# A change to a kernel

A Trainium2 kernel in Tile for eight cores. Each change is traced through the code before it is run; then its result is given, and at the end why.

## The inputs

From the reference program:

~~~python
D_MODEL = 1024
BATCH = 1
SEQ = 2048
DEPTH = 1
CHUNK = 64
N_META = 16
D_CONV = D_MODEL // 2
N_SB_HEADS = 8
SB_HEAD_DIM = 64
D_SB = N_SB_HEADS * SB_HEAD_DIM
D_MIX = D_CONV + D_SB
CONV_WIDTH = 31
Q_BLOCK = 128
D_IN_PROJ = 3 * D_CONV + 4 * D_SB
RMS_EPS = 1e-6
LN_EPS = 1e-5
kernel_name = "hymba_conformer_stickbreaking_trunk"
_drawn_inputs = setup_float32
def setup_float32(seed: int = 0) -> dict:
    key = jax.random.key(0)
    ks = jax.random.split(key, 12)
    f32 = jnp.float32
    nrm = lambda k, shape, s: jax.random.normal(k, shape, f32) * s
    return {
        "x": nrm(ks[0], (BATCH, SEQ, D_MODEL), 1.0),
        "meta_tokens": nrm(ks[1], (N_META, D_MODEL), 1.0),
        "pre_norm_g": 1.0 + nrm(ks[2], (DEPTH, D_MODEL), 0.02),
        "post_norm_g": 1.0 + nrm(ks[3], (DEPTH, D_MODEL), 0.02),
        "w_in": nrm(ks[4], (DEPTH, D_MODEL, D_IN_PROJ), D_MODEL ** -0.5),
        "conv_w": nrm(ks[5], (DEPTH, CONV_WIDTH, D_CONV), CONV_WIDTH ** -0.5),
        "conv_b": nrm(ks[6], (DEPTH, D_CONV), 0.02),
        "conv_ln_g": 1.0 + nrm(ks[7], (DEPTH, D_CONV), 0.02),
        "conv_ln_b": nrm(ks[8], (DEPTH, D_CONV), 0.02),
        "w_pw2": nrm(ks[9], (DEPTH, D_CONV, D_CONV), D_CONV ** -0.5),
        "b_pw2": nrm(ks[10], (DEPTH, D_CONV), 0.02),
        "w_out": nrm(ks[11], (DEPTH, D_MIX, D_MODEL), D_MIX ** -0.5),
    }
def setup_float32(seed=0):
    import zlib
    import numpy as np
    out = dict(_drawn_inputs(seed))
    spreads = {}
    factors = {'post_norm_g': 4.248,
     'conv_b': 3.023,
     'conv_ln_g': 4.783,
     'conv_ln_b': 5.923,
     'b_pw2': 3.341}
    for name, (base, spread) in spreads.items():
        noise = np.random.default_rng([zlib.crc32(name.encode()), seed]).standard_normal(out[name].shape)
        drawn = base * np.exp(spread * noise) if base else spread * noise
        out[name] = __import__('jax').numpy.asarray(drawn.astype(out[name].dtype))
    for name, factor in factors.items():
        out[name] = (out[name] * factor).astype(out[name].dtype)
    return out
def setup_inputs():
    return {k: jnp.asarray(v).astype(jnp.bfloat16) for k, v in setup_float32(0).items()}
~~~

## The kernel

This version passes the check below.

~~~python
import ml_dtypes
import numpy as np
import concourse.bass as bass
from concourse import mybir
DT = mybir.dt
ALU = mybir.AluOpType
AF = mybir.ActivationFunctionType
BF = DT.bfloat16
F32 = DT.float32
GROUPS = [list(range(8))]
NB = 16
A_BLKS = 8
B1 = 4
B2 = 3
KPAD = 128
def input_shard_spec():
    return {}
def _bf(a):
    return np.asarray(a, dtype=np.float32).astype(ml_dtypes.bfloat16)
def _consts():
    ident = np.eye(128, dtype=np.float32)
    q = np.arange(128)[:, None]
    k = np.arange(128)[None, :]
    neg = np.where(k < q, 0.0, -30000.0).astype(np.float32)
    m32 = (np.arange(128)[:, None] % 32 == np.arange(32)[None, :]).astype(np.float32)
    ones = np.full((128, 128), 1.0 / 512.0, np.float32)
    cst = np.concatenate([ident, neg, m32, ones], axis=1)
    sel = np.zeros((8, 76, 76), np.float32)
    for r in range(8):
        sel[r] = np.eye(76)
        if r == 0:
            sel[r, 0:30, 0:30] = 0
            for j in range(16):
                sel[r, 60 + j, 14 + j] = 1.0
    return _bf(cst), _bf(sel.reshape(8 * 76, 76))
def kernel(tc, ins, outs):
    nc = tc.nc
    out = outs[0]
    out2 = out[0]
    x = ins["x"][0]
    w_in = ins["w_in"][0]
    cst_np, sel_np = _consts()
    cst_d = nc.inline_tensor(cst_np, name="cst_tab")
    sel_d = nc.inline_tensor(sel_np, name="sel_tab")
    pid = nc.sync.partition_id()
    pidv = nc.vector.partition_id()
    pida = nc.scalar.partition_id()
    from contextlib import ExitStack
    es = ExitStack()
    P1 = es.enter_context(tc.tile_pool(name="const", bufs=1))
    W3 = es.enter_context(tc.tile_pool(name="work", bufs=3))
    W2 = es.enter_context(tc.tile_pool(name="work2", bufs=2))
    PZ = es.enter_context(tc.tile_pool(name="pz", bufs=2, space=bass.MemoryType.PSUM))
    PT = es.enter_context(tc.tile_pool(name="pt", bufs=2, space=bass.MemoryType.PSUM))
    PM = es.enter_context(tc.tile_pool(name="pm", bufs=3, space=bass.MemoryType.PSUM))
    PO = es.enter_context(tc.tile_pool(name="po", bufs=1, space=bass.MemoryType.PSUM))
    ET = mybir.EngineType
    es.enter_context(tc.manual_schedule(engines={ET.PE, ET.Activation, ET.DVE}))
    es.enter_context(nc.allow_non_contiguous_dma(reason="small strided loads"))
    def t1(shape, dt, name, tag=None):
        return P1.tile(shape, dt, name=name, tag=tag or name)
    def after(d, first):
        tc.add_manual_dep(d.ins, first.ins.name, mybir.DependencyInfo(mybir.DependencyClass.Sync, mybir.DependencyReason.DATA), reason="dma order")
    umT = t1([128, 8, 128], BF, "umT")
    nc.gpsimd.memset(umT[:], 0.0)
    warm = t1([1, 8], F32, "warm")
    nc.vector.memset(warm[:], 0.0)
    nc.scalar.activation(out=warm[:], in_=warm[:], func=AF.Sigmoid)
    xo = t1([128, 2, 1024], BF, "xo")
    hm = t1([76, 1024], BF, "hm", "T3")
    xv = x.rearrange("(b r p) d -> p r b d", b=2, r=8, p=128)
    nc.sync.dma_start(out=xo[:, 0, :], in_=xv[:, bass.ds(pid, 1), 0, :].rearrange("p r d -> p (r d)"))
    nc.sync.dma_start(out=xo[:, 1, :], in_=xv[:, bass.ds(pid, 1), 1, :].rearrange("p r d -> p (r d)"))
    nc.sync.dma_start(out=hm[0:30, :], in_=x[bass.ds((pid * 128 + 2018) % 2048, 30), :])
    nc.sync.dma_start(out=hm[30:60, :], in_=x[bass.ds(pid * 128 + 994, 30), :])
    cst = t1([128, 416], BF, "cst")
    nc.scalar.dma_start(out=cst[:], in_=cst_d[:, :])
    ident = cst[:, 0:128]
    negm = cst[:, 128:256]
    m32 = cst[:, 256:288]
    ones = cst[:, 288:416]
    vrow = t1([24, 128], BF, "vrow")
    nc.scalar.dma_start(out=vrow[0:8, :], in_=ins["pre_norm_g"][0].rearrange("(a p) -> a p", p=128))
    nc.gpsimd.dma_start(out=hm[60:76, :], in_=ins["meta_tokens"][:, :])
    for j, nm in enumerate(("conv_b", "conv_ln_g", "conv_ln_b", "b_pw2")):
        nc.gpsimd.dma_start(out=vrow[8 + 4 * j:12 + 4 * j, :], in_=ins[nm][0].rearrange("(a p) -> a p", p=128))
    wnat = t1([31, 512], BF, "wnat")
    nc.gpsimd.dma_start(out=wnat[:], in_=ins["conv_w"][0])
    wglu = t1([128, 8, 1536], BF, "wglu", "G")
    wv_ = w_in.rearrange("(k p) n -> p k n", p=128)
    wqkvg = t1([128, 8, 256], BF, "wqkvg")
    for j in range(4):
        q, i = (nc.sync, pid) if j < 2 else (nc.scalar, pida)
        q.dma_start(out=wqkvg[:, :, 64 * j:64 * j + 64], in_=wv_[:, :, bass.ds(i * 64 + 1536 + 512 * j, 64)])
    sel = t1([76, 76], BF, "sel")
    nc.sync.dma_start(out=sel[:], in_=sel_d[bass.ds(pid * 76, 76), :])
    nc.sync.dma_start(out=wglu[:, :, 512:768], in_=wv_[:, :, 512:768])
    wpw2 = t1([128, 4, 512], BF, "wpw2")
    pgb = t1([128, 1024], BF, "pgb")
    pgb2 = t1([128, 512], BF, "pgb2")
    xrB = t1([128, 2, 512], BF, "xrB")
    xrC = t1([128, 1024], BF, "xrC")
    def late_loads(first):
        after(nc.sync.dma_start(out=wpw2[:], in_=ins["w_pw2"][0].rearrange("(k p) n -> p k n", p=128)), first)
        after(nc.sync.dma_start(out=pgb[:], in_=ins["post_norm_g"][0:1, :].to_broadcast([128, 1024])), first)
        for h in range(2):
            after(nc.sync.dma_start(out=pgb2[64 * h:64 * h + 64, :], in_=ins["post_norm_g"][0:1, 512 * h:512 * h + 512].to_broadcast([64, 512])), first)
        for b in range(NB - A_BLKS):
            for h in range(2):
                p, c = 64 * h + 16 * (b % 4), b // 4
                after(nc.sync.dma_start(out=xrB[p:p + 16, c, :], in_=x[bass.ds(pid * 16 + 128 * (A_BLKS + b), 16), 512 * h:512 * h + 512]), first)
        after(nc.sync.dma_start(out=xrC[:], in_=x[128 * 15:2048, :]), first)
    vec = t1([128, 24], F32, "vec")
    g8 = t1([128, 8], F32, "g8")
    convb, lng, lnb, bpw = (vec[:, 8 + 4 * j:12 + 4 * j] for j in range(4))
    vps = PM.tile([128, 8], BF, name="vps", tag="m")
    nc.tensor.transpose(vps[:, :], vrow[0:8, :], ident[0:8, 0:8])
    nc.scalar.activation(out=g8[:], in_=vps[:], func=AF.Copy, scale=32.0)
    mhalf = t1([128, 4], F32, "mhalf")
    nc.gpsimd.memset(mhalf[:], -0.5)
    ss = t1([128, 5], F32, "ss")
    rs = t1([128, 3], F32, "rs")
    un = t1([128, 2, 1024], BF, "un", "T1")
    junkh = t1([128, 1024], BF, "junkh", "T5")
    def rstd(c, m, s2=None):
        a2 = 1024e-6 if s2 is None else ss[0:m, s2:s2 + 1]
        nc.vector.tensor_scalar(out=rs[0:m, c:c + 1], in0=ss[0:m, c:c + 1], scalar1=a2, scalar2=None if s2 is None else 1024e-6, op0=ALU.add, **({} if s2 is None else {"op1": ALU.add}))
        return nc.gpsimd.tensor_tensor(out=rs[0:m, c:c + 1], in0=rs[0:m, c:c + 1], in1=mhalf[0:m, 0:1], op=ALU.pow)
    uh = t1([76, 1024], BF, "uh", "T4")
    for b in range(2):
        nc.scalar.activation(out=un[:, b, 0:512], in_=xo[:, b, 0:512], func=AF.Square, accum_out=ss[:, b:b + 1])
        nc.vector.scalar_tensor_tensor(out=un[:, b, 512:1024], in0=xo[:, b, 512:1024], scalar=1.0, in1=xo[:, b, 512:1024], op0=ALU.mult, op1=ALU.mult, accum_out=ss[:, 3 + b:4 + b])
        rstd(b, 128, 3 + b)
    nc.scalar.activation(out=junkh[0:76, :], in_=hm[:], func=AF.Square, accum_out=ss[0:76, 2:3])
    nc.vector.tensor_scalar(out=un[:, 0, :], in0=xo[:, 0, :], scalar1=rs[:, 0:1], scalar2=None, op0=ALU.mult)
    nc.vector.tensor_scalar(out=un[:, 1, :], in0=xo[:, 1, :], scalar1=rs[:, 1:2], scalar2=None, op0=ALU.mult)
    rs_done = rstd(2, 76)
    def late_pool(inst):
        after(inst, rs_done)
    uT = t1([128, 2, 8, 128], BF, "uT")
    uall = [t1([128, 8, 1024], BF, f"uall{b}") for b in range(2)]
    uT_done, uT_act = {}, {}
    def norm_t(b):
        pt = PT.tile([128, 8, 128], BF, name="pt", tag="pt")
        pt2 = PM.tile([128, 8, 128], BF, name="pt2", tag="m")
        for k in range(8):
            nc.tensor.transpose((pt if k < 5 else pt2)[:, k, :], un[:, b, 128 * k:128 * k + 128], ident)
        uT_done[b] = nc.vector.tensor_tensor(out=uT[:, b, 0:5, :], in0=pt[:, 0:5, :], in1=g8[:, 0:5].unsqueeze(2).to_broadcast([128, 5, 128]), op=ALU.mult)
        for k in range(5, 8):
            uT_act[b] = nc.scalar.activation(out=uT[:, b, k, :], in_=pt2[:, k, :], func=AF.Copy, scale=g8[:, k:k + 1])
    def gather_u(b):
        with tc.collective(replica_groups=GROUPS, shared_outs=[uall[b][:]], sems=1, stream=f"u{b}") as cc:
            inc = cc.remote_dma_broadcast_einops(uall[b][:], uT[:, b, :, :].rearrange("p k t -> p (k t)"), remote_sem=cc.sems[0], repeat="R p f -> S p R f")
            cc.wait_inc(cc.sems[0], inc, acquire=[uall[b][:]])
    def load_glu(lo, hi, *firsts):
        d = nc.sync.dma_start(out=wglu[:, :, lo:hi], in_=wv_[:, :, lo:hi])
        for f in firsts:
            after(d, f)
        return d
    norm_t(0)
    gather_u(0)
    nc.vector.tensor_scalar(out=uh[:], in0=hm[:], scalar1=rs[0:76, 2:3], scalar2=None, op0=ALU.mult)
    norm_t(1)
    load_b = load_glu(768, 1024, uT_done[0], uT_act[0])
    load_glu(0, 512, uT_done[0], uT_act[0])
    mark = nc.gpsimd.memset(uall[1][0:1, 0, 0:8], 0.0)
    after(mark, load_b)
    gather_u(1)
    uav = [uall[b][:].rearrange("p r (k t) -> p r k t", k=8) for b in range(2)]
    def pe_warm(n):
        wm = PZ.tile([128, 512], F32, name="wm", tag="z")
        for _ in range(n):
            nc.tensor.matmul(wm[:, 0:256], ident, cst[:, 0:256], start=True, stop=True)
    pe_warm(6)
    ph = PM.tile([128, 8, 60], F32, name="ph", tag="m")
    pm = PM.tile([128, 8, 16], F32, name="pm", tag="m")
    for k in range(8):
        nc.tensor.matmul(ph[:, k, :], uh[:, 128 * k:128 * k + 128], sel[:, 0:60], start=True, stop=True)
        nc.tensor.matmul(pm[:, k, :], uh[:, 128 * k:128 * k + 128], sel[:, 60:76], start=True, stop=True)
    uhT = t1([128, 8, 60], BF, "uhT")
    nc.vector.tensor_tensor(out=uhT[:], in0=ph[:], in1=g8[:].unsqueeze(2).to_broadcast([128, 8, 60]), op=ALU.mult)
    nc.vector.tensor_tensor(out=umT[:, :, 112:128], in0=pm[:], in1=g8[:].unsqueeze(2).to_broadcast([128, 8, 16]), op=ALU.mult)
    xs = t1([128, 4, 2, 160], BF, "xs")
    late_pool(nc.gpsimd.memset(xs[:, :, :, 158:160], 0.0))
    sgb = t1([128, 4, 2, 158], BF, "sgb")
    X = t1([128, 4, 1280], BF, "X", "X")
    def glu_mm(half, cb):
        pg = PM.tile([128, 2, 158], F32, name="pg", tag="m")
        ws = [wglu[:, k, half + 128 * cb: half + 128 * cb + 128] for k in range(8)]
        for k in range(8):
            nc.tensor.matmul(pg[:, :, 30:158], ws[k], uT[:, :, k, :], start=(k == 0), stop=False, skip_group_check=True)
            if k == 4:
                yield pg
        for k in range(8):
            nc.tensor.matmul(pg[:, :, 0:30], ws[k], uhT[:, k, :].rearrange("p (s t) -> p s t", s=2), start=False, stop=(k == 7), skip_group_check=True)
    def glu_b():
        for cb in range(4):
            for pg in glu_mm(512, cb):
                pass
            nc.scalar.activation(out=sgb[:, cb, :, :], in_=pg[:], func=AF.Sigmoid)
            yield
    def glu_a():
        pg = None
        for cb in range(5):
            if cb:
                last = nc.vector.tensor_tensor(out=xs[:, cb - 1, :, 0:158], in0=pg[:], in1=sgb[:, cb - 1, :, :], op=ALU.mult)
            if cb < 4:
                for pg in glu_mm(0, cb):
                    yield
                yield
        xf = xs[:].rearrange("p c s t -> p (c s t)")
        for r in range(4):
            for g in range(4):
                q = nc.gpsimd if g == 0 or (g == 1 and r < 2) else nc.sync
                q.dma_start(out=X[32 * r:32 * r + 32, g, 0:1276], in_=xf[32 * g:32 * g + 32, r:r + 1276])
        late_loads(last)
        yield
    GB = glu_b()
    next(GB)
    wrep = t1([31, 16, 4, 32], BF, "wrep", "T2")
    late_pool(nc.gpsimd.tensor_copy(wrep[:], wnat[:].rearrange("p (g c) -> p g c", c=32).unsqueeze(2).to_broadcast([31, 16, 4, 32])))
    wps = PM.tile([128, 16, 32], F32, name="wps", tag="m")
    for g in range(16):
        nc.tensor.matmul(wps[:, g, :], wrep[:, g, :, :].rearrange("p f c -> p (f c)"), ident[0:31, 0:32], start=True, stop=True)
    wsel = t1([128, 16, 8], BF, "wsel")
    for r in range(4):
        nc.vector.tensor_copy(wsel[32 * r:32 * r + 32, :, :], wps[32 * r:32 * r + 32, :, :].rearrange("p g (d f) -> p g d f", f=4)[:, :, :, r])
    WD = t1([128, 128, 32], BF, "WD", "WD")
    for c in range(4):
        nc.gpsimd.tensor_tensor(out=WD[:, 32 * c:32 * c + 32, :], in0=wsel[:].rearrange("p g d -> p (g d)")[:, 32 * c:32 * c + 32].unsqueeze(2).to_broadcast([128, 32, 32]),
                                in1=m32.unsqueeze(1).to_broadcast([128, 32, 32]), op=ALU.mult)
    vps2 = PM.tile([128, 24], BF, name="vps2", tag="m")
    nc.tensor.transpose(vps2[:, :], vrow[:], ident[0:24, 0:24])
    nc.scalar.copy(vec[:, 8:24], vps2[:, 8:24])
    qk = t1([128, 2048], BF, "qk")
    kT = t1([128, KPAD + 2048], BF, "kT")
    after(nc.gpsimd.memset(kT[64:128, :], 0.0), uT_done[1])
    vv = t1([128, 17, 64], BF, "vv")
    gs = t1([128, 16, 64], BF, "gs")
    next(GB)
    pkm = PM.tile([128, 16], F32, name="pkm", tag="m")
    for k in range(8):
        nc.tensor.matmul(pkm[0:64, :], wqkvg[:, k, 64:128], umT[:, k, 112:128], start=(k == 0), stop=(k == 7))
    nc.vector.tensor_copy(kT[0:64, 112:128], pkm[0:64, :])
    pvm = PM.tile([128, 64], F32, name="pvm", tag="m")
    for k in range(8):
        nc.tensor.matmul(pvm[:], umT[:, k, :], wqkvg[:, k, 128:192], start=(k == 0), stop=(k == 7))
    nc.vector.tensor_copy(vv[:, 0, :], pvm[:])
    proj_done = {}
    def proj(j):
        b, r0 = j // 2, 4 * (j % 2)
        pq = PM.tile([128, 512], F32, name="pq", tag="m")
        for k in range(8):
            nc.tensor.matmul(pq[:], wqkvg[:, k, 0:128], uav[b][:, r0:r0 + 4, k, :], start=(k == 0), stop=(k == 7))
            if k % 2 == 1:
                yield
        nc.scalar.copy(kT[0:64, KPAD + 512 * j:KPAD + 512 * j + 512], pq[64:128, :])
        proj_done[j] = nc.scalar.copy(qk[:, 512 * j:512 * j + 512], pq[:])
        pv = PM.tile([128, 4, 128], F32, name="pv", tag="m")
        for i in range(4):
            for k in range(8):
                nc.tensor.matmul(pv[:, i, :], uav[b][:, r0 + i, k, :], wqkvg[:, k, 128:256], start=(k == 0), stop=(k == 7))
            yield
        nc.scalar.copy(vv[:, 1 + 4 * j:5 + 4 * j, :], pv[:, :, 0:64])
        sg = W2.tile([128, 4, 64], F32, name="sg")
        nc.scalar.activation(out=sg[:], in_=pv[:, :, 64:128], func=AF.Sigmoid)
        nc.vector.tensor_tensor(out=gs[:, 4 * j:4 * j + 4, :], in0=pv[:, :, 64:128], in1=sg[:], op=ALU.mult)
        yield
    NA = 3
    abufs = []
    for i in range(NA):
        ab = t1([128, KPAD + 2048], BF, f"ab{i}")
        late_pool(nc.gpsimd.memset(ab[:, 0:112], 0.0))
        abufs.append(ab)
    PB = [t1([128, 2072], F32, f"PB{i}") for i in range(2)]
    for pb_ in PB:
        late_pool(nc.gpsimd.memset(pb_[:, 2064:2065], 1.0))
    sA = t1([64, 8, 128], BF, "sA")
    sB1 = t1([64, 8, B1 * 16], BF, "sB1")
    sB2 = t1([64, 8, 64], BF, "sB2")
    late_pool(nc.gpsimd.memset(sB2[:], 0.0))
    fold = t1([128, 2, 64], F32, "fold")
    for h in range(2):
        late_pool(nc.gpsimd.tensor_tensor(out=fold[:, h, :], in0=ident[:, 0:64], in1=ident[:, 64:128], op=ALU.add))
    sC = t1([64, 128], BF, "sC")
    gsT = t1([64, 3, 128], BF, "gsT")
    rA = t1([128, 4, 128], BF, "rA")
    rB1 = t1([128, 4, B1 * 16], BF, "rB1")
    rB2 = t1([128, 4, 64], BF, "rB2")
    rC = t1([128, 4, 128], BF, "rC")
    def chunks(i):
        n = i + 1
        res = []
        while n > 0:
            if n > 4:
                c = 4
            elif n == 4:
                c = 2
            else:
                c = n
            res.append(c)
            n -= c
        return res
    class Chunk:
        pass
    seq = []
    for i in range(NB):
        hi = KPAD + 128 * (i + 1)
        cl = chunks(i)
        done = 0
        for ci, n in enumerate(cl):
            c = Chunk()
            c.i, c.first, c.last, c.hi = i, ci == 0, ci == len(cl) - 1, hi
            c.lo_b = hi - 128 * n
            c.lo = c.lo_b - 16 if c.last else c.lo_b
            c.w = c.hi - c.lo
            c.base = KPAD + 128 * (i + 1) - 2064
            c.b0 = c.lo_b // 128 - (1 if c.last else 0)
            c.nb = n + (1 if c.last else 0)
            c.j0, done = done, done + c.nb
            seq.append(c)
            hi = c.lo_b
    ob = PO.tile([128, 512], F32, name="ob")
    oblk = [ob[:, 64 * i:64 * i + 64] for i in range(2)]
    TB = {A_BLKS + B1 - 1: 0, A_BLKS + B1 + B2 - 1: 1, NB - 1: 2}
    oT = {i: ob[0:64, 128 + 128 * n:256 + 128 * n] for i, n in TB.items()}
    def st_z(c):
        z = PZ.tile([128, 512], F32, name="z", tag="z")
        nc.tensor.matmul(z[:, 0:c.w], qk[:, 128 * c.i:128 * c.i + 128], kT[:, c.lo:c.hi], start=True, stop=not c.first, skip_group_check=True)
        if c.first:
            nc.tensor.matmul(z[:, c.w - 128:c.w], ident, negm, start=False, stop=True, skip_group_check=True)
        c.s = W3.tile([128, 512], F32, name="s")
        nc.scalar.activation(out=c.s[:, 0:c.w], in_=z[:, 0:c.w], func=AF.Sigmoid, scale=-0.125)
    def st_scan(c):
        ab, Pb = abufs[c.i % NA], PB[c.i % 2]
        a0, a1 = c.lo - c.base, c.hi - c.base
        s = c.s
        nc.vector.tensor_tensor_scan(out=Pb[:, a0:a1][:, ::-1], data0=s[:, 0:c.w][:, ::-1], data1=s[:, 0:c.w][:, ::-1],
                                     initial=(1.0 if c.first else Pb[:, a1:a1 + 1]), op0=ALU.mult, op1=ALU.bypass)
        (nc.vector if c is seq[-1] else nc.gpsimd).tensor_tensor(out=ab[:, c.lo:c.hi], in0=Pb[:, a0 + 1:a1 + 1], in1=Pb[:, a0:a1], op=ALU.subtract)
    def st_T(c, dn):
        ab = abufs[c.i % NA] if c else None
        pt = PT.tile([128, 8, 128], BF, name="pt", tag="pt")
        if c:
            for j in range(c.nb):
                nc.tensor.transpose(pt[:, j, :], ab[:, 128 * (c.b0 + j):128 * (c.b0 + j) + 128], ident)
        if dn:
            i = dn.i
            ps = pt[0:64, 7, :]
            pe_last = nc.tensor.transpose(ps, dn.so[:], ident)
        if c:
            c.aT = W3.tile([128, 5, 128], BF, name="aT")
            ev = nc.scalar.copy(c.aT[:, 0:c.nb, :], pt[:, 0:c.nb, :])
            if dn:
                after(ev, pe_last)
        if dn:
            if i < A_BLKS:
                nc.scalar.copy(sA[:, i, :], ps)
            else:
                b, sB = (i - A_BLKS, sB1) if i < A_BLKS + B1 else (i - A_BLKS - B1, sB2)
                nc.scalar.copy(sB[:, :, 16 * b:16 * b + 16], ps.rearrange("d (s t) -> d s t", t=16))
    so_done, sb_done = {}, {}
    def gate_T(*blks):
        pg = PM.tile([128, 3, 128], BF, name="pgT", tag="m")
        for i in blks:
            nc.tensor.transpose(pg[0:64, TB[i], :], gs[:, i, :], ident)
        yield
        nc.scalar.copy(gsT[:], pg[0:64, :, :])
        yield
    def st_av(c):
        o = oblk[c.i % 2]
        for j in range(c.nb):
            if c.i in TB:
                mm = nc.tensor.matmul(oT[c.i], vv[:, c.b0 + j, :], c.aT[:, j, :], start=(c.j0 + j == 0), stop=(c.last and j == c.nb - 1), skip_group_check=True)
            else:
                mm = nc.tensor.matmul(o, c.aT[:, j, :], vv[:, c.b0 + j, :], start=(c.j0 + j == 0), stop=(c.last and j == c.nb - 1), skip_group_check=True)
            if c.j0 + j == 0 and c.i:
                after(mm, so_done[c.i - 1])
    def st_so(c):
        i = c.i
        if i in TB:
            b, dst = (i - A_BLKS, sB1) if i < A_BLKS + B1 else (i - A_BLKS - B1, sB2)
            dst = sC[:] if i == NB - 1 else dst[:, :, 16 * b:16 * b + 16]
            split = (lambda a: a) if i == NB - 1 else (lambda a: a.rearrange("d (s t) -> d s t", t=16))
            so_done[i] = sb_done[i] = nc.vector.tensor_tensor(out=dst, in0=split(oT[i]), in1=split(gsT[:, TB[i], :]), op=ALU.mult)
            return
        c.so = W2.tile([128, 64], BF, name="so")
        so_done[i] = nc.vector.tensor_tensor(out=c.so[:], in0=oblk[i % 2], in1=gs[:, i, :], op=ALU.mult)
    sent = {}
    def exch(dst, src, stream, rearrange=None, repeat=None, sizes=None, first=None):
        with tc.collective(replica_groups=GROUPS, shared_outs=[dst], sems=1, stream=stream) as cc:
            (recv,) = cc.sems
            inc = cc.remote_dma_broadcast_einops(dst, src, remote_sem=recv, rearrange=rearrange, repeat=repeat, sizes=sizes)
            sent[stream] = cc.last_trigger
            if first is not None:
                tc.add_manual_dep(cc.last_trigger.ins, first.ins.name, mybir.DependencyInfo(mybir.DependencyClass.NoSync, mybir.DependencyReason.DATA), reason="send order")
            cc.wait_inc(recv, inc, acquire=[dst])
    cT = t1([128, 2, 4, 128], BF, "cT")
    call = t1([128, 8, 512], BF, "call", "WD")
    def conv_path():
        yy = t1([128, 4, 2, 256], BF, "yy", "T1")
        pc = None
        for cb in range(5):
            if cb:
                nc.scalar.activation(out=yy[:, cb - 1, 0, :], in_=pc[:].rearrange("p s t -> p (s t)"), func=AF.Identity, bias=convb[:, cb - 1:cb])
                nc.scalar.activation(out=yy[:, cb - 1, 1, :], in_=pc[:].rearrange("p s t -> p (s t)"), func=AF.Square, bias=convb[:, cb - 1:cb])
            if cb == 4:
                break
            pc = PM.tile([128, 2, 128], F32, name="pc", tag="m")
            for d in range(8):
                for g in range(4):
                    nc.tensor.matmul(pc[32 * g:32 * g + 32, :, :], WD[:, (cb * 4 + g) * 8 + d, :],
                                     X[:, g, 320 * cb:320 * cb + 320].rearrange("p (s t) -> p s t", s=2)[:, :, 4 * d:4 * d + 128], start=(d == 0), stop=(d == 7),
                                     tile_position=(0, 32 * g), skip_group_check=True)
                if d % 4 == 3:
                    yield
        yield
        pst = PM.tile([128, 2, 256], F32, name="pst", tag="m")
        for cb in range(4):
            nc.tensor.matmul(pst[:].rearrange("p a t -> p (a t)"), ones, yy[:, cb, :, :].rearrange("p a t -> p (a t)"), start=(cb == 0), stop=(cb == 3))
        yield
        mu2 = t1([128, 2, 256], F32, "mu2")
        mub = t1([128, 256], BF, "mub")
        nc.scalar.activation(out=mu2[:, 0, :], in_=pst[:, 0, :], func=AF.Square)
        mu_done = nc.scalar.copy(mub[:], pst[:, 0, :])
        after(nc.vector.tensor_tensor(out=mu2[:, 1, :], in0=pst[:, 1, :], in1=mu2[:, 0, :], op=ALU.subtract), mu_done)
        yield
        vd = t1([128, 2], F32, "vd")
        vj = t1([128, 128], BF, "vj")
        for sg_ in range(2):
            nc.vector.scalar_tensor_tensor(out=vj[:], in0=mu2[:, 1, 128 * sg_:128 * sg_ + 128], scalar=0.0, in1=ident, op0=ALU.max, op1=ALU.mult, accum_out=vd[:, sg_:sg_ + 1])
        vr = t1([128, 2], F32, "vr")
        nc.vector.tensor_scalar(out=vr[:], in0=vd[:], scalar1=1e-5, scalar2=None, op0=ALU.add)
        nc.gpsimd.tensor_tensor(out=vr[:], in0=vr[:], in1=mhalf[:, 0:2], op=ALU.pow)
        yn = t1([128, 4, 256], BF, "yn", "T2")
        yn2 = t1([128, 4, 256], BF, "yn2", "T3")
        sl = t1([128, 4, 256], BF, "sl", "T4")
        lin = t1([128, 4, 256], BF, "lin", "T5")
        cs = t1([128, 4, 256], BF, "cs")
        dd = t1([128, 2, 128], BF, "dd")
        rb = t1([128, 256], BF, "rb")
        nc.vector.tensor_tensor(out=yn[:], in0=yy[:, :, 0, :], in1=mub[:].unsqueeze(1).to_broadcast([128, 4, 256]), op=ALU.subtract)
        yield
        for sg_ in range(2):
            nc.vector.tensor_scalar(out=dd[:, sg_, :], in0=ident, scalar1=vr[:, sg_:sg_ + 1], scalar2=512.0, op0=ALU.mult, op1=ALU.mult)
        yield
        prl = PM.tile([128, 256], F32, name="prl", tag="m")
        nc.tensor.matmul(prl[:], ones, dd[:].rearrange("p s t -> p (s t)"), start=True, stop=True)
        nc.scalar.copy(rb[:], prl[:])
        yield
        nc.vector.tensor_tensor(out=yn2[:], in0=yn[:], in1=rb[:].unsqueeze(1).to_broadcast([128, 4, 256]), op=ALU.mult)
        yield
        for h in range(3):
            if h:
                nc.vector.tensor_tensor(out=cs[:, 2 * h - 2:2 * h, :], in0=lin[:, 2 * h - 2:2 * h, :], in1=sl[:, 2 * h - 2:2 * h, :], op=ALU.mult)
            if h < 2:
                for cb in (2 * h, 2 * h + 1):
                    nc.scalar.activation(out=sl[:, cb, :], in_=yn2[:, cb, :], func=AF.Sigmoid, scale=lng[:, cb:cb + 1], bias=lnb[:, cb:cb + 1])
                    nc.vector.tensor_scalar(out=lin[:, cb, :], in0=yn2[:, cb, :], scalar1=lng[:, cb:cb + 1], scalar2=lnb[:, cb:cb + 1], op0=ALU.mult, op1=ALU.add)
            yield
        pp = None
        for co in range(5):
            if co:
                nc.vector.scalar_tensor_tensor(out=cT[:, :, co - 1, :], in0=pp[:], scalar=bpw[:, co - 1:co], in1=gate[:, co - 1, :, :], op0=ALU.add, op1=ALU.mult)
            if co == 4:
                break
            pp = PM.tile([128, 2, 128], F32, name="pp", tag="m")
            for k in range(4):
                nc.tensor.matmul(pp[:], wpw2[:, k, 128 * co:128 * co + 128], cs[:, k, :], start=(k == 0), stop=(k == 3))
            yield
        exch(call[:], cT[:, 1, :, :].rearrange("p c t -> p (c t)"), "c", repeat="R p f -> S p R f")
        yield
    gate = t1([128, 4, 2, 128], BF, "gate")
    def gate_path():
        pg = None
        for cb in range(5):
            if cb:
                sg = W2.tile([128, 2, 128], F32, name="sgt")
                nc.scalar.activation(out=sg[:], in_=pg[:], func=AF.Sigmoid)
                nc.vector.tensor_tensor(out=gate[:, cb - 1, :, :], in0=pg[:], in1=sg[:], op=ALU.mult)
            if cb == 4:
                break
            pg = PM.tile([128, 2, 128], F32, name="pgt", tag="m")
            for k in range(8):
                nc.tensor.matmul(pg[:], wglu[:, k, 1024 + 128 * cb:1024 + 128 * cb + 128], uT[:, :, k, :], start=(k == 0), stop=(k == 7))
                if k % 4 == 3:
                    yield
        nc.sync.dma_start(out=woc, in_=ins["w_out"][0, 0:512, :].rearrange("(k p) n -> p k n", p=128))
        wosv = ins["w_out"][0, 512:1024, :].rearrange("(h q l) n -> h l q n", h=8, q=4, l=16)
        for h in range(8):
            nc.sync.dma_start(out=wos[16 * h:16 * h + 16, :, :], in_=wosv[h])
        yield
    def outproj(cl, rs_, xres, y, res, tail):
        pz = [PM.tile([128, 512], F32, name="po", tag="m") for _ in range(2)]
        for k in range(4):
            for h in range(2):
                nc.tensor.matmul(pz[h][:], cl(k), woc[:, k, 512 * h:512 * h + 512], start=(k == 0), stop=False)
                if tail or h:
                    yield
        sq = W2.tile([128, 2], F32, name="sq")
        tt = W2.tile([128, 1024], BF, name="tt")
        r = W2.tile([128, 1], F32, name="rr")
        def square(h):
            return nc.scalar.activation(out=tt[:, 512 * h:512 * h + 512], in_=pz[h][:], func=AF.Square, scale=1.0 / 32, accum_out=sq[:, h:h + 1])
        def scaled(h):
            return nc.vector.tensor_tensor(out=tg[:, 512 * h:512 * h + 512], in0=pz[h][:], in1=pgb[:, 512 * h:512 * h + 512], op=ALU.mult)
        if tail:
            tg = t1([128, 1024], BF, "tg", "T1")
        for h in range(2):
            for k in range(4):
                nc.tensor.matmul(pz[h][:], rs_[:, k, :], wos[:, k, 512 * h:512 * h + 512], start=False, stop=(k == 3))
                if k % 2 and not tail:
                    yield
            done = square(h)
            if tail and h == 0:
                after(scaled(0), done)
        yield
        nc.vector.tensor_scalar(out=r[:], in0=sq[:, 0:1], scalar1=sq[:, 1:2], scalar2=1e-6, op0=ALU.add, op1=ALU.add)
        nc.gpsimd.tensor_tensor(out=r[:], in0=r[:], in1=mhalf[:, 0:1], op=ALU.pow)
        yield
        if tail:
            scaled(1)
            nc.scalar.activation(out=tt[:, 512:1024], in_=tg[:, 512:1024], func=AF.Copy, scale=r[:, 0:1])
            nc.vector.scalar_tensor_tensor(out=tt[:, 0:512], in0=tg[:, 0:512], scalar=r[:, 0:1], in1=xres[:, 0:512], op0=ALU.mult, op1=ALU.add)
            res(tt, 0)
            nc.vector.tensor_tensor(out=tt[:, 512:1024], in0=tt[:, 512:1024], in1=xres[:, 512:1024], op=ALU.add)
            res(tt, 1)
        else:
            for h in range(2):
                nc.scalar.activation(out=tt[:, 512 * h:512 * h + 512], in_=pz[h][:], func=AF.Copy, scale=r[:, 0:1])
            yield
            nc.vector.tensor_tensor(out=tt[:, 0:512], in0=tt[:, 0:512], in1=pgb[:, 0:512], op=ALU.mult)
            for h in range(2):
                c = slice(512 * h, 512 * h + 512)
                if h:
                    yield
                    nc.vector.tensor_tensor(out=tt[:, c], in0=tt[:, c], in1=pgb[:, c], op=ALU.mult)
                nc.vector.tensor_tensor(out=y[:, c], in0=tt[:, c], in1=xres[:, c], op=ALU.add)
        yield
    def outproj_b(cl, rs_, xres, y, tail):
        pz = PM.tile([128, 512], F32, name="po", tag="m")
        for k in range(4):
            for h in range(2):
                nc.tensor.matmul(pz[64 * h:64 * h + 64, :], cl(k), woc[:, k, 512 * h:512 * h + 512], start=(k == 0), stop=False, tile_position=(0, 64 * h), skip_group_check=True)
            if k % 2 == 1:
                yield
        for k in range(4):
            for h in range(2):
                nc.tensor.matmul(pz[64 * h:64 * h + 64, :], rs_[:, k, :], wos[:, k, 512 * h:512 * h + 512], start=False, stop=(k == 3), tile_position=(0, 64 * h), skip_group_check=True)
            if k % 2 == 1:
                yield
        sq = W2.tile([128, 2], F32, name="sq")
        tt = W2.tile([128, 512], BF, name="tt")
        r = W2.tile([128, 1], F32, name="rr")
        nc.scalar.activation(out=tt[:], in_=pz[:], func=AF.Square, scale=1.0 / 32, accum_out=sq[:, 0:1])
        yield
        pf = (PZ if tail else PM).tile([128, 512], F32, name="pf", tag="z" if tail else "m")[:, 0:1]
        nc.tensor.matmul(pf, fold[:].rearrange("p h t -> p (h t)"), sq[:, 0:1], start=True, stop=True)
        nc.vector.tensor_scalar(out=r[:], in0=pf, scalar1=1e-6, scalar2=None, op0=ALU.add)
        nc.gpsimd.tensor_tensor(out=r[:], in0=r[:], in1=mhalf[:, 0:1], op=ALU.pow)
        yield
        if tail:
            nc.vector.tensor_tensor(out=tt[:], in0=pz[:], in1=pgb2[:], op=ALU.mult)
            nc.vector.scalar_tensor_tensor(out=y[:], in0=tt[:], scalar=r[:, 0:1], in1=xres, op0=ALU.mult, op1=ALU.add)
        else:
            nc.scalar.activation(out=tt[:], in_=pz[:], func=AF.Copy, scale=r[:, 0:1])
            yield
            nc.vector.tensor_tensor(out=tt[:], in0=tt[:], in1=pgb2[:], op=ALU.mult)
            nc.vector.tensor_tensor(out=y[:], in0=tt[:], in1=xres, op=ALU.add)
        yield
    yA = t1([128, 1024], BF, "yA")
    yB1 = t1([128, 512], BF, "yB1", "T3")
    yB2 = t1([128, 512], BF, "yB2", "T5")
    yAall_ = t1([128, 8, 1024], BF, "yAall_", "uall0")
    yBall_ = t1([128, B1 + B2, 1024], BF, "yBall_", "uall1")
    yAall = yAall_[:]
    yB1all, yB2all = yBall_[:, 0:B1, :], yBall_[:, B1:B1 + B2, :]
    cB = t1([128, 4, 8, 16], BF, "cB")
    callv = call[:].rearrange("p r (c t) -> p r c t", c=4)
    wo = t1([128, 8, 1024], BF, "wo", "G")
    woc, wos = wo[:, 0:4, :], wo[:, 4:8, :]
    def drain(g):
        for _ in g:
            pass
    def copy_c():
        nc.vector.tensor_copy(cB[:], callv[:, :, :, bass.ds(pidv * 16, 16)].rearrange("p b c t -> p c b t"))
        yield
    def send_a():
        exch(rA[:], sA[:].rearrange("d s t -> d (s t)"), "s", rearrange="R (q l) (S f) -> S (R l) q f", sizes={"q": 4, "l": 16})
        yield
    def send_b(r, sb):
        exch(r[:], sb[:].rearrange("d s t -> d (s t)"), "s", rearrange="R (q l) (S f) -> S (R l) q f", sizes={"q": 4, "l": 16})
        yield
    def send_c():
        exch(rC[:], sC[:], "s", repeat="R (q l) t -> S (R l) q t", sizes={"q": 4, "l": 16})
        yield
    def halves(t):
        return [t[:, :, 512 * h:512 * h + 512] for h in range(2)]
    def send_y(name, yall, parts, rows, repeat, sizes=None, joint=False, behind=None):
        rows = rows.rearrange("(b p) d -> p b d", p=128)
        if joint:
            with tc.collective(replica_groups=GROUPS, shared_outs=[yall], sems=1, stream=f"{name}0") as cc:
                inc = sum(cc.remote_dma_broadcast_einops(d, s_, remote_sem=cc.sems[0], repeat=repeat, sizes=sizes) for d, s_ in zip(halves(yall), parts))
                cc.wait_inc(cc.sems[0], inc, acquire=[yall])
            yield
            for h in range(2):
                st = nc.sync.dma_start(out=halves(rows)[h], in_=halves(yall)[h])
                if h:
                    after(st, sb_done[A_BLKS + B1 + B2 - 1])
            yield
            return
        for h in range(2):
            exch(halves(yall)[h], parts[h], f"{name}{h}", repeat=repeat, sizes=sizes, first=sent.get(behind))
            if h == 0:
                yield
        for h in range(2):
            nc.sync.dma_start(out=halves(rows)[h], in_=halves(yall)[h])
        yield
    def send_yb(yall, y, b0, n, **kw):
        return send_y(f"yb{b0}_", yall, [y[64 * h:64 * h + 16 * n, :] for h in range(2)], out2[128 * b0:128 * (b0 + n), :], "R (b t) f -> S (R t) b f", {"b": n, "t": 16}, **kw)
    def store_c(y, h):
        nc.scalar.dma_start(out=out2[1920:2048, 512 * h:512 * h + 512], in_=y[:, 512 * h:512 * h + 512])
    P = [proj(j) for j in range(4)]
    GA, GT, CV = glu_a(), gate_path(), conv_path()
    OA = outproj(lambda k: cT[:, 0, k, :], rA[:], xo[:, 0, :], yA, None, False)
    OB1 = outproj_b(lambda k: cB[:, k, 0:4, :].rearrange("p b t -> p (b t)"), rB1[:], xrB[:, 0, :], yB1, False)
    OB2 = outproj_b(lambda k: cB[:, k, 4:8, :].rearrange("p b t -> p (b t)"), rB2[:], xrB[:, 1, :], yB2, True)
    OC = outproj(lambda k: callv[:, 7, k, :], rC[:], xrC[:], None, store_c, True)
    GG = gate_T(*TB)
    CC, SA, SB1, SB2, SC, SYA = copy_c(), send_a(), send_b(rB1, sB1), send_b(rB2, sB2), send_c(), send_y("ya", yAall, [yA[:, 512 * h:512 * h + 512] for h in range(2)], out2[0:1024, :], "R p f -> S p R f", behind="s")
    SYB1, SYB2 = send_yb(yB1all, yB1, A_BLKS, B1, joint=True), send_yb(yB2all, yB2, A_BLKS + B1, B2, behind="s")
    plan = {}
    def at(g, *ticks):
        for t in ticks:
            plan.setdefault(t, []).append(g)
    early = {}
    def pre(g, *ticks):
        for t in ticks:
            early.setdefault(t, []).append(g)
    at(GB, 0, 0, 0)
    at(GA, 0, 0, 0, 0, 1, 1, 1, 1, 2)
    at(P[1], 1, 2, 2, 2, 3, 3, 3, 4, 4)
    at(P[2], 4, 4, 5, 5, 5, 6, 6, 6, 7)
    at(CV, 7, 7, 7, 8, 8, 8, 9, 9, 9)
    at(CV, *range(10, 19))
    at(GT, 10, 11, 11, 12, 12, 13, 13, 14, 14)
    at(P[3], 15, 15, 16, 16, 17, 17, 18, 18, 19)
    at(SA, 18)
    at(CV, 19, 20, 21, 22, 23)
    at(OA, 22, 23, 24, 24, 25, 25, 26, 26, 27)
    pre(OA, 28, 30, 31, 32)
    at(CC, 27)
    at(GG, 20, 21)
    at(SB1, 30)
    at(SYA, 31, 32)
    at(OB1, 29, 30, 32, 33, 34)
    pre(OB1, 36, 37, 38)
    at(SYB1, 38, 43)
    at(OB2, 35, 37)
    at(SB2, 42)
    at(OC, 43)
    at(OB2, 44, 45)
    at(SC, 46)
    at(OC, 46)
    at(OB2, 46, 47)
    at(OC, 47, 47, 47, 47, 47, 47)
    at(OB2, 48)
    at(SYB2, 50, 50)
    at(OC, 51, 52, 53, 54)
    LAG = 3
    pe_warm(8)
    drain(P[0])
    load_glu(1024, 1536, proj_done[0])
    nch = len(seq)
    for t in range(nch + LAG):
        cur, told, vold, dn = (seq[t - d] if 0 <= t - d < nch else None for d in (0, LAG, LAG + 1, LAG + 2))
        dn = dn if dn and dn.last and dn.i not in TB else None
        tolds = {nch + 1: seq[-2:], nch + 2: []}.get(t, [told])
        volds = {nch + 2: seq[-2:]}.get(t, [vold] if vold else [])
        if cur:
            st_z(cur)
        if t < 28:
            for c in volds:
                st_av(c)
        for c in tolds:
            if c or dn:
                st_T(c, dn)
        if t >= 28:
            for c in volds:
                st_av(c)
        for c in volds:
            if c.last:
                st_so(c)
        for g in early.pop(t, ()):
            next(g, None)
        if cur:
            st_scan(cur)
        for g in plan.pop(t, ()):
            next(g, None)
    for t in sorted({*plan, *early}):
        for g in early.get(t, []) + plan.get(t, []):
            next(g, None)
    for g in [*P, GG, GB, GA, GT, CV, CC, OA, OB1, OB2, OC, SA, SB1, SB2, SC, SYA, SYB1, SYB2]:
        assert next(g, None) is None
    es.close()
~~~

## The check

Each version is built for the chip and then run in the instruction-level simulator with its race detector on. The run must end, and the outputs must be finite and agree with the reference within bounds. A version can fail by a data race, a semaphore race, a deadlock, NaN or inf, wrong values, a read of memory that it has not written, or a refusal by the build. The simulator fills memory that was never written with NaN and refuses most reads of bytes that still belong to an earlier tile. Tile gives a tile its slot at its first write; tiles of one tag take their slots in the order in which the code first writes them, while other ready work may be reordered; a deadlock over slots is found when the kernel is built.

## Change 1, to the kernel above

~~~diff
--- before.py
+++ after.py
@@ -255,7 +255,11 @@
             if k % 2 == 1:
                 yield
         nc.scalar.copy(kT[0:64, KPAD + 512 * j:KPAD + 512 * j + 512], pq[64:128, :])
+        if j == 3:
+            yield
         proj_done[j] = nc.scalar.copy(qk[:, 512 * j:512 * j + 512], pq[:])
+        if j == 3:
+            yield
         pv = PM.tile([128, 4, 128], F32, name="pv", tag="m")
         for i in range(4):
             for k in range(8):
@@ -644,13 +648,13 @@
     at(CV, 7, 7, 7, 8, 8, 8, 9, 9, 9)
     at(CV, *range(10, 19))
     at(GT, 10, 11, 11, 12, 12, 13, 13, 14, 14)
-    at(P[3], 15, 15, 16, 16, 17, 17, 18, 18, 19)
+    at(P[3], 15, 16, 17, 18, 19, 20, 22, 23, 24, 25, 26)
     at(SA, 18)
     at(CV, 19, 20, 21, 22, 23)
     at(OA, 22, 23, 24, 24, 25, 25, 26, 26, 27)
     pre(OA, 28, 30, 31, 32)
     at(CC, 27)
-    at(GG, 20, 21)
+    at(GG, 27, 28)
     at(SB1, 30)
     at(SYA, 31, 32)
     at(OB1, 29, 30, 32, 33, 34)
~~~

### Trace

1. The diff, hunk by hunk.
 - Hunk 1: in `proj`, only for j=3, it adds a yield after the `kT` copy and another after the `qk` copy. It touches the lifetime of `pq` (pool PM, tag "m", 3 slots) and when `pv` (same tag) opens.
 - Hunk 2: P[3] runs at 15-20 and 22-26 in place of 15,15,...,19. `GG` moves from 20,21 to 27,28, which moves `pgT` (tag "m") and `gsT`.

2. Does the number of ticks match the number of yields? P[3] yields at k=1,3,5,7 (4), after `kT`, after `qk`, after each of four `pv` groups, and once at the end: 4+2+4+1 = 11. The list 15,16,17,18,19,20,22,23,24,25,26 has 11 entries. The ticks therefore match the yields; the closing `assert next(g, None) is None` holds in any case, since these yields are bare.

3. Are the projected blocks ready in time? Chunks start per block at i=0:0, 1:1, 2:2, 3:3, 4:5, 5:7, 6:9, 7:11, 8:14, 9:17, 10:20, 11:23, 12:27, 13:31, 14:35, 15:39, so nch=44. `st_z` of block 12 at tick 27 reads `qk` and `kT`, traced at 20 and 19. Its `st_av` comes at 31, after the `vv` copy at 26. `st_so` for block 12 is at 34, after `gs` at 26. These reads close.

4. Does `gsT` still precede its first reader? `gate_T` transposes `gs` for blocks 11, 14 and 15. P[3] writes the last two at 26, and the transposes come at 27. The copy to `gsT` is at 28. Block 11's last chunk is 26, so its `st_so` is at 26+4=30. This closes.

5. How many tag "m" tiles are live during the moved span? At ticks 15-18 only `pq` is held: GT ended at 14, and `prl` was copied at 14.
 - CV's nexts: 9 by tick 9, then one per tick, so next 19 at tick 19 opens `pp` for co=0. At each of ticks 20, 21 and 22 the previous `pp` is read into `cT` and a new one opened. The co=3 `pp`, opened at 22, is read at 23.
 - At 19-20, `pq` and one or two `pp` tiles fit. `pq` ends with the `qk` copy at 20.

6. Tick 22 by hand. The order in `plan[22]` follows the `at` calls: P[3], CV, OA.
 - P[3], seventh next: `pv = PM.tile(...)`, first matmuls for i=0. Its last reads are the `sg` activation and the `gs` product at 26.
 - CV: `cT` for co=2 reads the old `pp`, then the new `pp` (co=3) is written.
 - OA, first next: `pz = [PM.tile(...) for _ in range(2)]`. With tail False, `if tail or h: yield` lets k=0 write both h=0 and h=1 before yielding.
 - Live in program order: `pv`, `pp` (co=3), `pz[0]`, `pz[1]`. That is four against `bufs=3`. Before the change P[3] finished at 19, leaving three at this tick.

7. Can the fourth first write be rescued by an early release? `pz[0]` can take the co=2 slot: that `cT` product on VectorE follows only scan 22, whose z matmul is already ahead on TensorE. `pz[1]` then needs one of three releases.
 - `pz[0]` is held until `activation(out=tt..., AF.Copy)` at 30, after matmuls traced later.
 - `pv` needs its i=1..3 matmuls, traced at 23-25.
 - `pp` co=3 needs `scalar_tensor_tensor(out=cT[:, :, co - 1, :]...)` at 23. Its matmuls are done, but VectorE meets scan 23 first, because `st_scan(cur)` precedes the `plan` loop.
 - Scan 23 needs the sigmoid of `st_z(seq[23])`, whose matmul sits on TensorE after `pz[1]`'s first write.

8. Is that order fixed? `tc.manual_schedule(engines={ET.PE, ET.Activation, ET.DVE})` names all three engines; its body is not printed, but by its name the written order holds. The Trainium skill's PSUM page states that VectorE's queue is strict FIFO and that matmuls run in program order, so the chip would not untangle it either. The cycle is: `pz[1]` write → z matmul 23 → sigmoid 23 → scan 23 → `cT` co=3 → release of `pp` → `pz[1]` write.

9. Remaining places: at 27-28 `pgT` joins `pz[0]` and `pz[1]`, making three. OB1's `pz` at 29 follows the `gsT` copy, again three. No second overflow appears there. The `gs`, `vv` and `kT` regions are unchanged, so there is no new operand to check for legality.

10. Weighing: data readiness and yield counts hold, while tick 22 asks for four PSUM slots of a three-slot tag, with every release behind the blocked write. The forecast is a slot deadlock, found while building. The remaining doubt is whether the unseen scheduling mode could move z matmul 23 ahead.

Verdict before the run: it deadlocks (chance of passing: 6 in 100).

### Result

The version deadlocked.

~~~text
concourse.bass_interp.DeadlockException: Deadlock detected!
Tile yBall__385 (needed by I-1749, InstRemoteDMABroadcastHostgenTriggerAnt from kernel.py::606) is waiting for a slot of tag 'uall1' of pool 'const' (bufs=1); all of that tag's slots are held by uall1_186.
Tile po_1347 (needed by I-1349, InstMatmult from kernel.py::501) is waiting for a slot of tag 'm' of pool 'pm' (bufs=3); all of that tag's slots are held by po_1346, pp_1341, pv_1331.
If the tiles on a line above must be live at the same time, raise bufs= for their tag or give some of them another tag.
Core 0, ins I-1351, InstMatmult from kernel.py::333 deadlocked waiting for instruction I-1349, InstMatmult from kernel.py::501 to start in instruction I-1351
Core 0, ins I-1352, InstMatmult from kernel.py::335 deadlocked waiting for instruction I-1351, InstMatmult from kernel.py::333 to start in instruction I-1352
Core 0, ins I-1354, InstActivation from kernel.py::337 deadlocked waiting for instruction I-1352, InstMatmult from kernel.py::335 to complete in instruction I-1354
Core 0, ins I-1354, InstActivation from kernel.py::337 deadlocked waiting for instruction I-1351, InstMatmult from kernel.py::333 to complete in instruction I-1354
Core 0, ins I-1355, InstMatmult from kernel.py::380 deadlocked waiting for instruction I-1352, InstMatmult from kernel.py::335 to start in instruction I-1355
Core 0, ins I-1356, InstMatmult from kernel.py::380 deadlocked waiting for instruction I-1355, InstMatmult from kernel.py::380 to start in instruction I-1356
Core 0, ins I-1357, InstMatmult from kernel.py::380 deadlocked waiting for instruction I-1356, InstMatmult from kernel.py::380 to start in instruction I-1357
Core 0, ins I-1359, InstMatmult from kernel.py::350 deadlocked waiting for instruction I-1357, InstMatmult from kernel.py::380 to start in instruction I-1359
[cut]
~~~

## Trying a fix

Steps 6 to 8 found this fault. `po_1347`, needed by I-1349, is `pz[1]`; holders `po_1346`, `pp_1341` and `pv_1331` are `pz[0]`, the co=3 `pp` and `pv`. I-1351 is the z matmul of chunk 23 behind it. The `uall1` wait, likely, only follows the stall.

~~~diff
--- before.py
+++ after.py
@@ -649,5 +649,5 @@
     at(CV, *range(10, 19))
     at(GT, 10, 11, 11, 12, 12, 13, 13, 14, 14)
-    at(P[3], 15, 16, 17, 18, 19, 20, 22, 23, 24, 25, 26)
+    at(P[3], 15, 16, 17, 18, 19, 20, 24, 24, 25, 25, 26)
     at(SA, 18)
     at(CV, 19, 20, 21, 22, 23)
~~~

Tick 22 now holds `pp` co=3 and both `pz`, three slots. `pv` opens at 24, after the `cT` product at 23, and ends at 26 before `pgT` at 27. The list still has 11 entries; `vv` and `gs` still finish at 26, before their readers. `uall1` is last read at 25, well before `SYB1` at 38. The remaining risk is a fault that the stall hid, such as a later slot or collective ordering; the counts make it small. Chance of passing: 92 in 100.

The patched version passed the check.

The run confirms that the patched order builds and passes the simulator; it was not run on a chip. The patch cures the fault: the `pv` work waits until tick 24, after the last `pp` is read. It gives up the even pace there, with two steps each at 24 and 25 and none at 22 and 23. The added yields, the end at 26 and the `GG` move stay; none of them was tested alone.

## Why change 1 failed

The rule is in the message: tag "m" has bufs=3, and a fourth first write waits until a holder's last use. That the wait closes into a circle comes from the written order of the code, in which the release of the last `pp` sits behind the next chunk's scan.

In the first kernel P[3] ended at 19, so no `pv` was live when OA opened its pair. More slots were no way out: by the pools' bufs, `pz`, `pt`, `pm` and `po` already take 2+2+3+1 = 8 PSUM banks.

On a chip. The build stops while the instructions are being ordered, so no program exists and nothing reaches a chip.

The trace in hindsight. The forecast was right. Steps 6 and 7 decided it: four tag "m" tiles at tick 22, with the release of `pp` behind scan 23. Step 8 rested on left-out lines, "its body is not printed, but by its name the written order holds". The message settles that doubt and the one left in step 10: I-1351 waits for I-1349 to start. The 'uall1' line was not foreseen; it is likely a consequence, since later `pv` matmuls still read `uall1`. Step 9 named no second overflow, and the patched version passed.

To carry over. When a generator's ticks are stretched, recount at each tick the live tiles of each tag it uses, across all generators, against bufs. Where the count is higher, check for each release whether it sits behind the blocked write in the written order.
